# A change to a kernel

A Trainium2 kernel in Tile. Each change is traced through the code before it is run; then its result is given, and at the end why.

## The inputs

From the reference program:

~~~python
D_MODEL = 1024
BATCH = 1
SEQ = 1024
DEPTH = 1
ATTN_WIDTH = D_MODEL // 2
SSM_WIDTH = D_MODEL - ATTN_WIDTH
HEAD_DIM = 64
N_Q_HEADS = ATTN_WIDTH // HEAD_DIM
N_KV_HEADS = 2
Q_PER_KV = N_Q_HEADS // N_KV_HEADS
KV_WIDTH = N_KV_HEADS * HEAD_DIM
WINDOW = 128
BLOCK = 128
SSM_GROUP = 16
N_SSM_GROUPS = SSM_WIDTH // SSM_GROUP
STATE = 64
D_FF = 4 * D_MODEL
IN_WIDTH = ATTN_WIDTH + 2 * KV_WIDTH + SSM_WIDTH
N_MOD = 6
EPS = 1e-6
NEG_INF = -1e30
DT_MIN = 1e-3
DT_MAX = 1e-1
kernel_name = "hymba_swa_s5_sqrelu_adaln"
_drawn_inputs = setup_inputs
def setup_inputs(seed: int = 0) -> dict:
    key = jax.random.key(seed)
    ks = jax.random.split(key, 32)
    f32 = jnp.float32
    def nrm(k, shape, scale):
        return jax.random.normal(k, shape, f32) * scale
    def gain(k, shape):
        return 1.0 + 0.05 * jax.random.normal(k, shape, f32)
    L, G, P, C = DEPTH, N_SSM_GROUPS, STATE, SSM_GROUP
    n_idx = jnp.arange(P, dtype=f32)[None, None, :]
    return {
        "x": nrm(ks[0], (BATCH, SEQ, D_MODEL), 1.0),
        "c": nrm(ks[1], (BATCH, D_MODEL), 1.0),
        "w_ada": nrm(ks[2], (L, D_MODEL, N_MOD * D_MODEL), 0.5 * D_MODEL ** -0.5),
        "b_ada": nrm(ks[3], (L, N_MOD * D_MODEL), 0.02),
        "pre_mix_g": gain(ks[4], (L, D_MODEL)),
        "w_in": nrm(ks[5], (L, D_MODEL, IN_WIDTH), D_MODEL ** -0.5),
        "attn_sinks": nrm(ks[6], (L, N_Q_HEADS), 0.5),
        "lam_re": -0.5 * jnp.exp(0.05 * jax.random.normal(ks[7], (L, G, P), f32)),
        "lam_im": math.pi * n_idx + 0.01 * jax.random.normal(ks[8], (L, G, P), f32),
        "log_dt": jax.random.uniform(ks[9], (L, G), f32, math.log(DT_MIN), math.log(DT_MAX)),
        "b_re": nrm(ks[10], (L, G, P, C), (2.0 * C) ** -0.5),
        "b_im": nrm(ks[11], (L, G, P, C), (2.0 * C) ** -0.5),
        "c_re": nrm(ks[12], (L, G, C, P), (2.0 * P) ** -0.5 * 4.0),
        "c_im": nrm(ks[13], (L, G, C, P), (2.0 * P) ** -0.5 * 4.0),
        "d_skip": nrm(ks[14], (L, SSM_WIDTH), 1.0),
        "w_glu": nrm(ks[15], (L, SSM_WIDTH, SSM_WIDTH), SSM_WIDTH ** -0.5),
        "b_glu": nrm(ks[16], (L, SSM_WIDTH), 0.02),
        "attn_out_g": gain(ks[17], (L, ATTN_WIDTH)),
        "ssm_out_g": gain(ks[18], (L, SSM_WIDTH)),
        "w_out": nrm(ks[19], (L, D_MODEL, D_MODEL), D_MODEL ** -0.5),
        "post_mix_g": gain(ks[20], (L, D_MODEL)),
        "pre_mlp_g": gain(ks[21], (L, D_MODEL)),
        "w_mlp_in": nrm(ks[22], (L, D_MODEL, D_FF), D_MODEL ** -0.5),
        "w_mlp_out": nrm(ks[23], (L, D_FF, D_MODEL), D_FF ** -0.5),
        "post_mlp_g": gain(ks[24], (L, D_MODEL)),
    }
def setup_inputs(seed=0):
    import zlib
    import numpy as np
    out = dict(_drawn_inputs(seed))
    spreads = {}
    factors = {'pre_mix_g': 3.466,
     'attn_sinks': 3.321,
     'lam_re': 8.0,
     'b_glu': 8.0,
     'attn_out_g': 5.806,
     'ssm_out_g': 5.423,
     'post_mix_g': 3.548,
     'pre_mlp_g': 3.499,
     'post_mlp_g': 4.282}
    for name, (base, spread) in spreads.items():
        noise = np.random.default_rng([zlib.crc32(name.encode()), seed]).standard_normal(out[name].shape)
        drawn = base * np.exp(spread * noise) if base else spread * noise
        out[name] = __import__('jax').numpy.asarray(drawn.astype(out[name].dtype))
    for name, factor in factors.items():
        out[name] = (out[name] * factor).astype(out[name].dtype)
    return out
~~~

## The kernel

This version passes the check below. Parts that the changes do not touch are left out, as marked.

~~~python
import math
from contextlib import ExitStack
import concourse.bass as bass
import concourse.tile as tile
from concourse import mybir
from concourse._compat import with_exitstack
from concourse.masks import make_identity
F32 = mybir.dt.float32
F32R = mybir.dt.float32r
BF16 = mybir.dt.bfloat16
AF = mybir.ActivationFunctionType
ALU = mybir.AluOpType
AX = mybir.AxisListType
P = 128
D = 1024
S = 1024
NT = 8
KC = 8
FF = 4096
NF = FF // P
G = 32
CI = 16
NST = 64
W = 512
EPS = 1e-6
BIG = 1e31
SLOPES = [2.0 ** (-(h + 1)) for h in range(8)]
@with_exitstack
def tile_hymba(ctx: ExitStack, tc: tile.TileContext, x, c, w_ada, b_ada, pre_mix_g, w_in,
               attn_sinks, lam_re, lam_im, log_dt, b_re, b_im, c_re, c_im, d_skip, w_glu,
               b_glu, attn_out_g, ssm_out_g, w_out, post_mix_g, pre_mlp_g, w_mlp_in,
               w_mlp_out, post_mlp_g, out, dbg=None):
    nc = tc.nc
    V, A, PL, T, SY = nc.vector, nc.scalar, nc.gpsimd, nc.tensor, nc.sync
    x = x[0].rearrange("(c j) d -> j c d", j=NT)
    out = out[0].rearrange("(c j) d -> j c d", j=NT)
    w_ada, w_in, w_glu, w_out = w_ada[0], w_in[0], w_glu[0], w_out[0]
    w1, w2 = w_mlp_in[0], w_mlp_out[0]
    cp = ctx.enter_context(tc.tile_pool(name="const", bufs=1))
    sp = ctx.enter_context(tc.tile_pool(name="slots", bufs=1))
    pp = ctx.enter_context(tc.tile_pool(name="psum", bufs=1, space=bass.MemoryType.PSUM))
    dp = ctx.enter_context(tc.tile_pool(name="dram", bufs=1, space=bass.MemoryType.DRAM))
    cnt = [0]
    def nm(s):
        cnt[0] += 1
        return f"{s}_{cnt[0]}"
    def ct(shape, dt, name):
        return cp.tile(shape, dt, tag=name, name=nm(name))
    def slot(tag, shape, dt, name):
        return sp.tile(shape, dt, tag=tag, name=nm(name))
    NBANK = {"A": 4, "B": 2, "C": 1, "D": 1}
    def ps(tag, name="ps"):
        return pp.tile([P, 512], F32, tag=tag, name=nm(name), bufs=NBANK[tag])
    rot = [0]
    def psR(tags, name="pr"):
        rot[0] += 1
        return ps(tags[rot[0] % len(tags)], name)
    def mark(name):
        if dbg is not None and "_marks" in dbg:
            dbg["_marks"].append((name, nc.cur_bb.bb.instructions[-1].name))
    def bc(ap, axis, n):
        a = ap.unsqueeze(axis)
        sh = list(a.shape)
        sh[axis] = n
        return a.broadcast_to(sh)
    def f32(ap):
        return ap.bitcast(F32)
    def mm3(ps, lh, ll, rh, rl, first, last):
        T.matmul(ps, lh, rh, start=first, stop=False)
        T.matmul(ps, lh, rl, start=False, stop=False)
        T.matmul(ps, ll, rh, start=False, stop=last)
    def tt(e, o, a, b, op):
        e.tensor_tensor(o, a, b, op=op)
    MUL, ADD, SUB = ALU.mult, ALU.add, ALU.subtract
    vrow = slot("G2S", [P, P], F32, "vrow")
    SY.dma_start(vrow[0:8], c.rearrange("o (r f) -> (o r) f", f=P))
    ident = ct([P, P], F32, "ident")
    make_identity(nc, ident)
    prm = slot("S7", [G, 16, NST], F32, "prm")
    lam = prm[:, 0:2]
    ldt = ct([G, 1], F32, "ldt")
# ... lines 82 to 86 left out
    def small_loads():
        vrow = S5[:, 3840:3968]
        A.dma_start(vrow[0:8], pre_mlp_g.rearrange("o (r f) -> (o r) f", f=P))
        A.dma_start(vrow[8:12], b_glu.rearrange("o (r f) -> (o r) f", f=P))
        for kv in range(2):
            A.dma_start(vrow[12:16, kv * 64:kv * 64 + 64],
                        attn_out_g[0].rearrange("(k i d) -> k i d", k=2, i=4)[kv])
        A.dma_start(vrow[16:20], ssm_out_g.rearrange("o (r f) -> (o r) f", f=P))
        A.dma_start(dsk, d_skip[0].rearrange("(g c) -> g c", c=CI))
        A.dma_start(snk, attn_sinks[0].partition_broadcast(P))
    xn = [slot(f"B{8 + h}", [P, 4, D], F32, "xn") for h in range(2)]
    w_ada_k = w_ada.rearrange("(q p) (s k f) -> p q s k f", p=P, s=6, f=P)
    wur = slot("S4", [P, 2, 512], F32, "wur")
    ad = {}
    def pin(ins):
        tc.keep_in_program_order(ins)
    def load_x(j):
        pin(SY.dma_start(xn[j // 4][:, j % 4, :], x[j]))
    def load_k(k):
        ad[k] = []
        for q in range(2):
            a = slot((("S0", "S1"), ("S2", "S3"), ("S6", "G2S"))[k % 3][q], [P, 4, 2, P], F32, "ad")
            for s in range(2):
                pin(SY.dma_start(a[:, :, s, :], w_ada_k[:, 4 * q:4 * q + 4, s, k, :]))
            ad[k].append(a)
    def load_wu(k):
        pin(SY.dma_start(wur[:, k % 2], w_in[k * P:(k + 1) * P, 768:1280]))
    for j in range(4):
        load_x(j)
    pin(SY.dma_start(vrow[64:112], b_ada.rearrange("o (r f) -> (o r) f", f=P)))
    pin(SY.dma_start(vrow[112:120], pre_mix_g.rearrange("o (r f) -> (o r) f", f=P)))
    load_k(0)
    for k in range(2):
        load_wu(k)
    ones = ct([P, P], F32, "ones")
    V.memset(ones, 1.0)
    sgn = ct([P, 2], F32, "sgn")
    V.memset(sgn[0:64, 0:1], 1.0)
    V.memset(sgn[64:128, 0:1], -1.0)
    V.memset(sgn[0:64, 1:2], -1.0)
    V.memset(sgn[64:128, 1:2], 1.0)
    nhalf = ct([P, 16], F32, "nhalf")
    V.memset(nhalf, -0.5)
    junk = ct([P, D], BF16, "junk")
    vt = ct([P, 84], F32, "vt")
    cT, bT = vt[:, 0:8], vt[:, 8:56]
    g_mix, g_mlp, bglu, g_att, g_ssm = vt[:, 56:64], vt[:, 64:72], vt[:, 72:76], vt[:, 76:80], vt[:, 80:84]
    vps = ps("D")
    T.transpose(vps[:, 0:8], vrow[0:8], ident[0:8, 0:8])
    V.tensor_copy(cT, vps[:, 0:8])
    cact = ct([P, KC], F32, "cact")
    A.activation(cact, cT, AF.Tanh, scale=0.5)
    V.tensor_scalar(cact, cact, 0.5, 0.5, op0=MUL, op1=ADD)
    tt(V, cact, cact, cT, MUL)
    vps = ps("C", "vps")
    T.transpose(vps[:, 0:56], vrow[64:120], ident[64:120, 64:120])
    V.tensor_copy(vt[:, 8:64], vps[:, 0:56])
    bsc = ct([P, 2, KC], F32, "bsc")
    V.tensor_scalar(bsc[:, 0], bT[:, 8:16], 1.0, None, op0=ADD)
    V.tensor_scalar(bsc[:, 1], bT[:, 32:40], 1.0, None, op0=ADD)
    def rsqrt(o, i):
        PL.tensor_scalar(o, i, EPS, None, op0=ADD)
        tt(PL, o, o, nhalf[:, 0:1], ALU.pow)
    mark("SSM parameters")
    pb = prm[:, 2:8]
    dtc = ct([G, 2], F32, "dtc")
    hpi = ct([G, 1], F32, "hpi")
    def params0():
        V.memset(pb[:, 0], math.e)
        tt(PL, dtc[:, 0:1], pb[:, 0, 0:1], ldt, ALU.pow)
        V.tensor_scalar(dtc[:, 1:2], dtc[:, 0:1], 0.5, None, op0=MUL)
        A.activation(pb[:, 1], lam[:, 0], AF.Tanh, scale=dtc[:, 1:2])
        V.tensor_scalar(pb[:, 2], pb[:, 1], -1.0, 1.0, op0=MUL, op1=ADD)
        V.reciprocal(pb[:, 2], pb[:, 2])
        V.scalar_tensor_tensor(pb[:, 2], pb[:, 1], 1.0, pb[:, 2], op0=ADD, op1=MUL)
        V.tensor_scalar(pb[:, 3], lam[:, 1], dtc[:, 0:1], None, op0=MUL)
        MAGIC = 12582912.0
        C1, C2 = 6.28125, 0.0019350051879882812
        C3 = 2 * math.pi - C1 - C2
        V.tensor_scalar(pb[:, 4], pb[:, 3], 1.0 / (2 * math.pi), MAGIC, op0=MUL, op1=ADD)
        V.tensor_scalar(pb[:, 4], pb[:, 4], MAGIC, None, op0=SUB)
        for cc in (C1, C2, C3):
            V.scalar_tensor_tensor(pb[:, 3], pb[:, 4], -cc, pb[:, 3], op0=MUL, op1=ADD)
# ... lines 170 to 172 left out
        A.activation(pb[:, 5], pb[:, 3], AF.Sin)
        A.activation(pb[:, 4], pb[:, 4], AF.Sin, scale=-1.0, bias=hpi)
    par = ct([P, 4, G], F32, "par")
    fr, fi = par[:, 2], par[:, 3]
    def params1():
        pk = prm[:, 8:16].rearrange("p (o h) n -> p o h n", o=4)
# ... lines 179 to 184 left out
        tt(PL, q0, q0, q1, ADD)
        V.tensor_scalar(q2, ar_, -1.0, None, op0=ADD)
        tt(PL, pk[:, 2, 0], q2, lr, MUL)
        tt(PL, q1, ai_, li, MUL)
        tt(PL, pk[:, 2, 0], pk[:, 2, 0], q1, ADD)
        tt(PL, pk[:, 3, 0], ai_, lr, MUL)
        tt(PL, q1, q2, li, MUL)
        tt(PL, pk[:, 3, 0], pk[:, 3, 0], q1, SUB)
        V.reciprocal(q1, q0)
        for o in (2, 3):
            tt(PL, pk[:, o, 0], pk[:, o, 0], q1, MUL)
        V.tensor_copy(pk[:, :, 1], pk[:, :, 0])
        pps = ps("C", "pps")
        for o in range(4):
            T.transpose(pps[:, o * G:(o + 1) * G], pk[:, o].rearrange("p a b -> p (a b)"), ident[0:G, 0:G])
        V.tensor_copy(par, pps[:, 0:4 * G].rearrange("p (o g) -> p o g", o=4))
    mark("pre-mix norm")
    ms = ct([P, NT], F32, "ms")
    rr = ct([P, NT], F32, "rr")
    def norm_x(j):
        t = xn[j // 4][:, j % 4, :]
        A.activation(junk, t, AF.Square, scale=1.0 / 32.0, accum_out=ms[:, j:j + 1])
        rsqrt(rr[:, j:j + 1], ms[:, j:j + 1])
        if j != 2:
            V.tensor_scalar(t, t, rr[:, j:j + 1], None, op0=MUL)
        else:
            A.activation(t, t, AF.Copy, scale=rr[:, j:j + 1])
    def w_split(k):
        wr = wur[:, k % 2]
        A.activation(wuh[:, k, :], wr, AF.Copy)
        tt(PL, wul[:, k, :], wr, f32(wuh[:, k, :]), SUB)
    wuh = slot("B4", [P, KC, 512], F32R, "wuh")
    wul = slot("B5", [P, KC, 512], F32R, "wul")
    for j in range(4):
        norm_x(j)
        if j == 2:
            w_split(0)
    mark("SSM parameters 2")
    S5 = slot("B7", [P, 4096], F32, "s5")
    braw = S5[:, 0:1024].rearrange("p (v g c) -> p v g c", v=2, g=G)
    craw = S5[:, 1024:1536].rearrange("p (q n) -> p q n", q=4)
    def c_loads():
        for h in range(2):
            src = (c_re, c_im)[h][0]
            pin(SY.dma_start(craw[:, :, 64 * h:64 * h + 64], src.rearrange("(q g) c n -> (g c) q n", q=4)))
    bb = S5[:, 2048:3072].rearrange("p (v g c) -> p v g c", v=2, g=G)
    pw = ct([P, 2, 8, G], F32, "pw")
    tw = S5[:, 3584:3840].rearrange("p (s g) -> p s g", s=8)
    def cpow(w, n, E_):
        m = 1
        while m < n:
            a_r, a_i = bc(w[:, 0, m - 1], 1, m), bc(w[:, 1, m - 1], 1, m)
            b_r, b_i = w[:, 0, 0:m], w[:, 1, 0:m]
            o_r, o_i = w[:, 0, m:2 * m], w[:, 1, m:2 * m]
            t = tw[:, 0:m]
            tt(E_, o_r, b_r, a_r, MUL)
            tt(E_, t, b_i, a_i, MUL)
            tt(E_, o_r, o_r, t, SUB)
            tt(E_, o_i, b_r, a_i, MUL)
            tt(E_, t, b_i, a_r, MUL)
            tt(E_, o_i, o_i, t, ADD)
            m *= 2
    def b_loads():
        for h in range(2):
            src = (b_re, b_im)[h][0]
            pin(SY.dma_start(braw[64 * h:64 * h + 64, 0], src.rearrange("g p c -> p g c")))
    def params2():
        A.activation(braw[0:64, 1], braw[64:128, 0], AF.Copy, scale=-1.0)
        A.activation(braw[64:128, 1], braw[0:64, 0], AF.Copy)
        tb = S5[:, 3072:3584].rearrange("p (g c) -> p g c", g=G)
        frb, fib = bc(fr, 2, CI), bc(fi, 2, CI)
        tt(PL, bb[:, 0], braw[:, 0], frb, MUL)
        tt(PL, tb, braw[:, 1], fib, MUL)
        tt(PL, bb[:, 0], bb[:, 0], tb, ADD)
        tt(PL, bb[:, 1], braw[:, 1], frb, MUL)
        tt(PL, tb, braw[:, 0], fib, MUL)
        tt(PL, bb[:, 1], bb[:, 1], tb, SUB)
        V.tensor_copy(pw[:, :, 0], par[:, 0:2])
        cpow(pw, 8, PL)
    def vecs2():
        small_loads()
        vps = ps("C", "vps")
        T.transpose(vps[:, 0:20], S5[0:20, 3840:3968], ident[0:20, 0:20])
        V.tensor_copy(vt[:, 64:84], vps[:, 0:20])
        V.tensor_scalar(bgl, bglu, 0.5, None, op0=MUL)
        V.tensor_scalar(nsk, snk, -1.0, None, op0=MUL)
    bgl = ct([P, 4], F32, "bgl")
    nsk = ct([P, 8], F32, "nsk")
    Ft = slot("B6", [P, G, P], F32, "F")
    def f_group(qg):
        gs = slice(4 * qg, 4 * qg + 4)
        eq = S5[:, 3072:3584].rearrange("p (g s c) -> p g s c", g=4, s=8)
        e2 = S5[:, 3584:4096].rearrange("p (g s c) -> p g s c", g=4, s=8)
        shp = [P, 4, 8, CI]
        pwr = pw[:, 0, :, gs].rearrange("p s g -> p g s").unsqueeze(3).broadcast_to(shp)
        pwi = pw[:, 1, :, gs].rearrange("p s g -> p g s").unsqueeze(3).broadcast_to(shp)
        tt(PL, eq, bc(bb[:, 0, gs], 2, 8), pwr, MUL)
        tt(PL, e2, bc(bb[:, 1, gs], 2, 8), pwi, MUL)
        tt(V, eq, eq, e2, ADD)
        fps = ps("C", "fps")
        for g in range(4):
            T.transpose(fps[:, g * P:(g + 1) * P], eq[:, g].rearrange("p s c -> p (s c)"), ident)
        A.activation(Ft[:, gs].rearrange("p g n -> p (g n)"), fps, AF.Copy)
    mark("startup")
    G1 = ct([P, KC], F32, "G1")
    sh1 = ct([P, KC], F32, "sh1")
    hh = [slot(f"B{0 + h}", [P, KC, 512], F32R, "h1h") for h in range(2)]
    hl = [slot(f"B{2 + h}", [P, KC, 512], F32R, "h1l") for h in range(2)]
    acc1 = slot("G1S", [P, 2, 2, 2 * P], F32, "acc1")
    hf = slot("S5", [P, 2, 512], F32, "hf")
    ups = {}
    def u_step(j, k):
        if k == 0:
            ups[j] = ps("A", "u")
        h, o = j // 4, (j % 4) * P
        mm3(ups[j], hh[h][:, k, o:o + P], hl[h][:, k, o:o + P], wuh[:, k, :], wul[:, k, :],
            k == 0, k == KC - 1)
    def h_step(k, h):
        tp = ps("B", "xt")
        for jj in range(4):
            T.transpose(tp[:, jj * P:(jj + 1) * P], xn[h][:, jj, k * P:(k + 1) * P], ident)
        full = hf[:, k % 2]
        A.activation(full, tp, AF.Identity, scale=G1[:, k:k + 1], bias=sh1[:, k:k + 1])
        A.activation(hh[h][:, k, :], full, AF.Copy)
        tt(V, hl[h][:, k, :], full, f32(hh[h][:, k, :]), SUB)
    load_k(1)
    load_k(2)
    for k in range(KC):
# ... lines 313 to 320 left out
        if k == 7:
            for j in range(4, 8):
                load_x(j)
            c_loads()
        aps = ps("D", "aps")
        accs = [acc1[:, k % 2, q] for q in range(2)]
        for i in range(4):
            for q in range(2):
                src = ad[k][q][:, i].rearrange("p s f -> p (s f)")
                sc = cact[:, 4 * q + i:4 * q + i + 1]
                if i == 0:
                    A.activation(accs[q], src, AF.Copy, scale=sc)
                else:
                    V.scalar_tensor_tensor(accs[q], src, sc, accs[q], op0=MUL, op1=ADD)
        if k:
            tt(V, accs[0], accs[0], accs[1], ADD)
        for s in range(2):
            for q in range(1 if k else 2):
                T.matmul(aps[:, s:s + 1], accs[q][:, s * P:(s + 1) * P], ones[:, 0:1],
                         start=(q == 0), stop=(q == 1 or k > 0))
        V.tensor_scalar(sh1[:, k:k + 1], aps[:, 0:1], bT[:, k:k + 1], None, op0=ADD)
        V.scalar_tensor_tensor(G1[:, k:k + 1], aps[:, 1:2], bsc[:, 0, k:k + 1], g_mix[:, k:k + 1],
                               op0=ADD, op1=MUL)
# ... lines 344 to 357 left out
    def ada_acc(s, tag, raws, ld):
        acc = slot(tag, [P, D], F32, "macc")
        for q in range(KC):
            ab = slot(raws[q % len(raws)], [P, D], F32, "adm")
            ld(SY.dma_start(ab, w_ada_m[q, s]))
            if q == 0:
                V.tensor_scalar(acc, ab, cact[:, 0:1], None, op0=MUL)
            else:
                V.scalar_tensor_tensor(acc, ab, cact[:, q:q + 1], acc, op0=MUL, op1=ADD)
            yield acc
    G2 = ct([P, KC], F32, "G2")
    sh2 = ct([P, KC], F32, "sh2")
    RAWS = ("S3", "S6", "S7", "G2S")
    def mods2():
        for s in (3, 4):
            for acc in ada_acc(s, "G1S", RAWS, pin):
                yield
            mp = ps("D", "mp")
            for k in range(KC):
                T.matmul(mp[:, k:k + 1], acc[:, k * P:(k + 1) * P], ones[:, 0:1], start=True, stop=True)
            if s == 3:
                tt(V, sh2, mp[:, 0:KC], bT[:, 24:32], ADD)
            else:
                tt(V, G2, mp[:, 0:KC], bsc[:, 1], ADD)
                tt(V, G2, G2, g_mlp, MUL)
            yield
    def gate(s, tag, gain, raws, tmp_tag, ld):
        for acc in ada_acc(s, tag, raws, ld):
            yield
        brow = slot(tmp_tag, [1, D], F32, "brow")
        ld(SY.dma_start(brow, b_ada[:, s * D:(s + 1) * D]))
        tt(V, acc[0:1], acc[0:1], brow, ADD)
        gb = slot(tmp_tag, [P, D], F32, "gb")
        ld(SY.dma_start(gb, gain[0].partition_broadcast(P)))
        for h in range(2):
            gp = ps("D", "gp")
            sl = slice(h * 512, h * 512 + 512)
            T.matmul(gp, ones, acc[:, sl], start=True, stop=True)
            tt(V, gb[:, sl], gp, gb[:, sl], MUL)
        V.tensor_copy(acc, gb)
        gates[s] = acc
    gates = {}
    def background():
        yield from mods2()
        yield from gate(2, "G1S", post_mix_g, RAWS, "S3", pin)
    bg = background()
    def bg_steps(n):
        for _ in range(n):
            next(bg, None)
# ... lines 407 to 421 left out
    U = slot("B9", [P, G, P], F32, "U")
# ... lines 423 to 446 left out
    H = st[:, 512:768].rearrange("p (C g) -> p C g", g=G)
# ... lines 448 to 460 left out
    u1, u2 = st[:, 0:G], st[:, G:2 * G]
# ... lines 462 to 480 left out
        tg = S5[:, 3072:3968].rearrange("p (g s c) -> p g s c", g=8, s=7)
# ... lines 482 to 508 left out
    A.activation(Tt, bc(ident, 1, G), AF.Copy, scale=0.0)
# ... lines 510 to 514 left out
    for qg in range(8):
        p_ = qg % 3 == 0
        E_ = PL if p_ else V
# ... lines 518 to 535 left out
        wr = slot("S0", [P, KC, P], F32, "wr")
        whi = slot("S1", [P, KC, P], F32R, "whi")
        wlo = slot("S2", [P, KC, P], F32R, "wlo")
# ... lines 539 to 548 left out
        pq = [ps("A", "pq") for _ in range(2)]
# ... lines 550 to 579 left out
    AB = slot("B0", [P, 4, 1024], F32, "AB")
    SB = AB[:, 0:2].rearrange("p a (u i k) -> p (a u) i k", u=2, i=4)
    Vd = AB[:, 2].rearrange("p (n d) -> p n d", n=8)
    PB = slot("B1", [P, 4, 1024], F32, "PB")
# ... lines 584 to 587 left out
    before = AB[:, 3, 640:768]
# ... lines 589 to 599 left out
    V.tensor_scalar(dtab, rf, rc, None, op0=ADD)
    V.tensor_scalar(tmp, dtab, 0.0, None, op0=ALU.is_lt)
    V.scalar_tensor_tensor(tmp, dtab, 128.0, tmp, op0=ALU.is_ge, op1=ADD)
# ... lines 603 to 605 left out
        tp = ps("B", "vt")
# ... lines 607 to 613 left out
    def unit_heads(t, u):
        return t.rearrange("p (v t i) -> p t v i", v=2, t=2)[:, u % 2]
    def scores(u, hook=None):
# ... lines 617 to 621 left out
        sps = [ps("A", "sc") for _ in range(2)]
        sc = [sps[e // 2][:, 256 * (e % 2) + 128 * k0:256 * (e % 2) + 256] for e in range(4)]
        prev = None
        for i in range(2):
            for t in range(2):
                for kv in range(2):
# ... lines 628 to 634 left out
                    if prev is not None:
                        tc.add_manual_dep(ins.ins, prev.ins.name,
# ... lines 637 to 666 left out
    def probs_t(u):
        Sb = SB[:, u % 4]
        tp = ps("B", "pt")
        for i in range(4):
            T.transpose(tp[:, i * P:(i + 1) * P], Sb[:, i], ident)
        A.activation(PB[:, u % 3, 0:512], tp, AF.Copy)
        if u >= 2:
            e_ = u // 2 >= 8
            src = PB[:, u % 3, 0:512] if e_ else tp
            tt(PL if e_ else V, PB[:, u % 3, 512:1024].rearrange("p (i q) -> p i q", i=4),
               src.rearrange("p (i q) -> p i q", i=4), bc(before, 1, 4), MUL)
    def values(n):
        op = ps("A", "pv")
        for u in (2 * n, 2 * n + 1):
            PT = PB[:, u % 3]
# ... lines 682 to 703 left out
    def glu_w(m):
        wr = wgr[:, m % 2]
        wg = slot("S1", [P, 2, 4, P], F32R, "wg")
        whi, wlo = wg[:, 0], wg[:, 1]
        SY.dma_start(wr, w_glu_m[:, :, m, :])
        A.activation(whi, wr, AF.Copy)
        tt(V, wlo, wr, f32(whi), SUB)
        glw[m] = (whi, wlo)
    def glu(m, h):
        whi, wlo = glw[m]
        gp = ps("D", "gl")
        sl = slice(h * 512, h * 512 + 512)
        for k in range(4):
            mm3(gp, whi[:, k, :], wlo[:, k, :], zh[:, k, sl], zl[:, k, sl], k == 0, k == 3)
        sg = sgb[:, h]
        A.activation(sg, gp, AF.Tanh, scale=0.5, bias=bgl[:, m:m + 1])
        V.tensor_scalar(sg, sg, 0.5, 0.5, op0=MUL, op1=ADD)
        zs = zsb[:, h]
        tt(PL, zs, f32(zh[:, m, sl]), f32(zl[:, m, sl]), ADD)
        tt(PL, sg, sg, zs, MUL)
        A.activation(hd[1][h][:, 0, m], sg, AF.Copy)
        tt(V, hd[1][h][:, 1, m], sg, f32(hd[1][h][:, 0, m]), SUB)
        if m == 0:
            tt(PL, sss[:, sl], sg, sg, MUL)
        else:
            tt(PL, sg, sg, sg, MUL)
            tt(PL, sss[:, sl], sss[:, sl], sg, ADD)
    ra = ct([P, 16], F32, "ra")
    def rms(v, ss):
        rp = ps("D", "rp")
        o = ra[:, 8 * v:8 * v + 8]
        for j in range(NT):
            T.matmul(rp[:, j:j + 1], ss[:, j * P:(j + 1) * P], ones[:, 0:1], start=True, stop=True)
        V.tensor_scalar(o, rp[:, 0:8], 1.0 / W, EPS, op0=MUL, op1=ADD)
        tt(PL, o, o, nhalf[:, 0:8], ALU.pow)
    woh, wol, wor = {}, {}, {}
    def wout_load(v, i):
        wr = wor[v, i] = slot(("S0", "S3", "S1", "S2")[i], [P, D], F32, "wor")
        if v == 0:
            for kv in range(2):
                r0 = (kv * 4 + i) * 64
                SY.dma_start(wr[64 * kv:64 * kv + 64, :], w_out[r0:r0 + 64, :])
        else:
            SY.dma_start(wr, w_out[W + i * P:W + (i + 1) * P, :])
    def wout_hi(v, i):
        A.activation(woh[v][:, i, :], wor[v, i], AF.Copy, scale=(g_att, g_ssm)[v][:, i:i + 1])
    def wout_lo(v, i):
        if (v, i) in [(1, 1), (1, 3)]:
            PL.tensor_scalar(wor[v, i], wor[v, i], (g_att, g_ssm)[v][:, i:i + 1], None, op0=MUL)
            return PL.tensor_tensor(wol[v][:, i, :], wor[v, i], f32(woh[v][:, i, :]), op=SUB)
        return V.scalar_tensor_tensor(wol[v][:, i, :], wor[v, i], (g_att, g_ssm)[v][:, i:i + 1],
                                      f32(woh[v][:, i, :]), op0=MUL, op1=SUB)
    def wol0():
        wol[0] = slot("B5", [P, 4, D], F32R, "wol")
        for i in range(4):
            pin(wout_lo(0, i))
# ... lines 760 to 763 left out
    for n in range(8):
# ... lines 765 to 769 left out
        for u in (2 * n, 2 * n + 1):
            if u + 3 < 16:
                scores(u + 3, wol0 if u + 3 == 15 else None)
            probs_t(u)
        values(n)
# ... lines 775 to 777 left out
        if n == 4:
            rms(1, sss)
            woh[1] = slot("B8", [P, 4, D], F32R, "woh")
            wol[1] = slot("B7", [P, 4, D], F32R, "wol")
            woh[0] = slot("B6", [P, 4, D], F32R, "woh")
            for i in range(4):
                wout_load(1, i)
# ... lines 785 to 789 left out
    mark("output projection")
    h2h = [slot(("B0", "B2")[h], [P, KC, 512], F32R, "h2h") for h in range(2)]
    h2l = [slot(("B1", "B9")[h], [P, KC, 512], F32R, "h2l") for h in range(2)]
    xs = dp.tile([NT, P, D], F32, name="xs")
    m1s = ct([P, 4, NT], F32, "m1s")
    def h2_part(j, mx_):
        h, o = j // 4, (j % 4) * P
        full = slot("S3", [P, KC, P], F32, "h2f")
        for q in range(2):
            tp = psR("BC", "x2t")
            ks = slice(4 * q, 4 * q + 4)
            for i in range(4):
                k = 4 * q + i
                T.transpose(tp[:, i * P:(i + 1) * P], mx_[:, k * P:(k + 1) * P], ident)
            for i in range(4):
                k = 4 * q + i
                A.activation(full[:, k], tp[:, i * P:(i + 1) * P], AF.Identity, scale=G2[:, k:k + 1],
                             bias=sh2[:, k:k + 1])
            V.tensor_copy(h2h[h][:, ks, o:o + P], full[:, ks])
            tt(V, h2l[h][:, ks, o:o + P], full[:, ks], f32(h2h[h][:, ks, o:o + P]), SUB)
    mx = {}
    def po_half(j, v):
        h, o = j // 4, (j % 4) * P
        if v == 1:
            mx[j] = slot(("S6", "S7", "S1")[j % 3], [P, D], F32, "mix")
        for nh in range(2):
            sl = slice(nh * 512, nh * 512 + 512)
            p_ = ps("A", "po")
            for i in range(4):
                T.matmul(p_, hd[v][h][:, 0, i, o:o + P], woh[v][:, i, sl], start=i == 0, stop=False)
                T.matmul(p_, hd[v][h][:, 1, i, o:o + P], woh[v][:, i, sl], start=False, stop=False)
            for i in range(4):
                T.matmul(p_, hd[v][h][:, 0, i, o:o + P], wol[v][:, i, sl], start=False, stop=i == 3)
            if v == 1:
                A.activation(mx[j][:, sl], p_, AF.Copy, scale=ra[:, 8 + j:9 + j])
            else:
                V.scalar_tensor_tensor(mx[j][:, sl], p_, ra[:, j:j + 1], mx[j][:, sl], op0=MUL, op1=ADD)
    po_half(0, 1)
    po_half(1, 1)
    mark("rms, wout")
    rms(0, ssa)
    def rsqrt2(o, i0, i1):
        PL.tensor_scalar(o, i0, i1, EPS, op0=ADD, op1=ADD)
        tt(PL, o, o, nhalf[:, 0:1], ALU.pow)
    def residual(j):
        jc = slice(j, j + 1)
        xin = slot("S4", [P, D], F32, "xin")
        SY.dma_start(xin, x[j])
        mx_ = mx[j]
        if j < NT - 1:
            A.activation(junk, mx_, AF.Square, scale=1.0 / 32.0, accum_out=m1s[:, 0, jc])
            tt(PL, mx_, mx_, g1p, MUL)
            rsqrt(m1s[:, 1, jc], m1s[:, 0, jc])
            V.scalar_tensor_tensor(xin, mx_, m1s[:, 1, jc], xin, op0=MUL, op1=ADD)
            SY.dma_start(xs[j], xin)
            A.activation(junk, xin, AF.Square, scale=1.0 / 32.0, accum_out=m1s[:, 2, jc])
            rsqrt(m1s[:, 3, jc], m1s[:, 2, jc])
            V.tensor_scalar(mx_, xin, m1s[:, 3, jc], None, op0=MUL)
            return
        hv = [slice(0, 512), slice(512, 1024)]
        mg = slot("B8", [P, 4, D], F32, "mg")[:, 0]
        for e, sl in enumerate(hv):
            A.activation(junk[:, sl], mx_[:, sl], AF.Square, scale=1.0 / 32.0, accum_out=mls[:, e:e + 1])
            tt(V, mg[:, sl], mx_[:, sl], g1p[:, sl], MUL)
        rsqrt2(m1s[:, 1, jc], mls[:, 0:1], mls[:, 1:2])
        for e, sl in enumerate(hv):
            V.scalar_tensor_tensor(xin[:, sl], mg[:, sl], m1s[:, 1, jc], xin[:, sl], op0=MUL, op1=ADD)
            A.activation(junk[:, sl], xin[:, sl], AF.Square, scale=1.0 / 32.0, accum_out=mls[:, 2 + e:3 + e])
        SY.dma_start(xs[j], xin)
        rsqrt2(m1s[:, 3, jc], mls[:, 2:3], mls[:, 3:4])
        for sl in hv:
            V.tensor_scalar(mx_[:, sl], xin[:, sl], m1s[:, 3, jc], None, op0=MUL)
    mls = ct([P, 4], F32, "mls")
    for j in range(NT):
        if j >= 2:
            po_half(j, 1)
        po_half(j, 0)
        if j:
            h2_part(j - 1, mx[j - 1])
        residual(j)
    h2_part(NT - 1, mx[NT - 1])
    mark("MLP")
    acc = [slot(("B3", "B4")[h], [P, 4, D], F32, "facc") for h in range(2)]
    fr_ = slot("B8", [P, 4, S], F32, "ftmp")
    w1c = w1.rearrange("(k p) (c f) -> c p k f", p=P, f=P)
    w2c = w2.rearrange("(c p) d -> c p d", p=P)
    w1t = {}
    f2s = {}
    def mlp_w(ci):
        b = ci % 2
        wr = slot("S0", [P, KC, P], F32, "w1r")
        SY.dma_start(wr, w1c[ci])
        whi = slot(("S1", "S5")[b], [P, KC, P], F32R, "w1h")
        wlo = slot("S2" if b == 0 else ("G2S" if ci == 1 else "S4"), [P, KC, P], F32R, "w1l")
        A.activation(whi, wr, AF.Copy)
        tt(V, wlo, wr, f32(whi), SUB)
        w1t[ci] = (whi, wlo)
        t = f2s[ci] = slot("B0" if ci == NF - 1 else ("B7", "B6", "B5")[ci % 3], [P, 4, S], F32R, "f2w2")
        wr2 = slot("S3", [P, D], F32, "w2r")
        SY.dma_start(wr2, w2c[ci])
        A.activation(t[:, 2], wr2, AF.Copy)
        tt(V, t[:, 3], wr2, f32(t[:, 2]), SUB)
    def mlp_in(ci, h):
        b = ci % 2
        whi, wlo = w1t[ci]
        t = f2s[ci]
        sl = slice(h * 512, h * 512 + 512)
        p_ = ps("A", "fi")
        for k in range(KC):
            mm3(p_, whi[:, k, :], wlo[:, k, :], h2h[h][:, k, :], h2l[h][:, k, :], k == 0, k == KC - 1)
        r_, s_ = fr_[:, b, sl], fr_[:, 2 + b, sl]
        A.activation(r_, p_, AF.Relu)
        tt(PL, s_, r_, r_, MUL)
        A.activation(t[:, 0, sl], r_, AF.Square)
        tt(V, t[:, 1, sl], s_, f32(t[:, 0, sl]), SUB)
    m2s = ct([P, 4, NT], F32, "m2s")
    def mlp_out(cs, last):
        for j in range(NT):
            o = j * P
            cols = [slice(0, 512), slice(512, 1024)]
            if last:
                xin = slot(("S0", "S4", "S6", "S7")[j % 4], [P, D], F32, "xo")
                SY.dma_start(xin, xs[j])
                if j == NT - 1:
                    cols = [slice(0, 512), slice(512, 768), slice(768, 1024)]
            for e_, sl in enumerate(cols):
                p_ = psR("BBCD", "fo")[:, 0:sl.stop - sl.start]
                for e, ci in enumerate(cs):
                    t = f2s[ci]
                    mm3(p_, t[:, 0, o:o + P], t[:, 1, o:o + P], t[:, 2, sl], t[:, 3, sl], e == 0, e == len(cs) - 1)
                a = acc[j // 4][:, j % 4, sl]
                if cs[0] == 0:
                    A.activation(a, p_, AF.Copy)
                else:
                    tt(V, a, a, p_, ADD)
                if last:
                    A.activation(junk[:, sl], a, AF.Square, scale=1.0 / 32.0, accum_out=m2s[:, e_, j:j + 1])
                    ag = fr_[:, j % 4, sl]
                    tt(V if j == NT - 1 else PL, ag, a, g2p[:, sl], MUL)
            if last:
                r_ = m2s[:, 3, j:j + 1]
                if j == NT - 1:
                    tt(PL, m2s[:, 0, j:j + 1], m2s[:, 0, j:j + 1], m2s[:, 1, j:j + 1], ADD)
                rsqrt2(r_, m2s[:, 0, j:j + 1], m2s[:, len(cols) - 1, j:j + 1])
                for sl in cols[::-1]:
                    V.scalar_tensor_tensor(xin[:, sl], fr_[:, j % 4, sl], r_, xin[:, sl], op0=MUL, op1=ADD)
                    SY.dma_start(out[j][:, sl], xin[:, sl])
    mlp_w(0)
    mlp_w(1)
    for h in range(2):
        for ci in range(2):
            mlp_in(ci, h)
    for b in range(NF // 2 - 2):
        mlp_w(2 * b + 2)
        mlp_in(2 * b + 2, 0)
        mlp_in(2 * b + 2, 1)
        if b == 1:
            for _ in gate(5, "G2S", post_mlp_g, ("S6",), "S7", lambda i: i):
                pass
            g2p = gates[5]
        mlp_out([2 * b, 2 * b + 1], False)
        mlp_w(2 * b + 3)
        mlp_in(2 * b + 3, 0)
        mlp_in(2 * b + 3, 1)
    for ci in (NF - 2, NF - 1):
        mlp_w(ci)
        mlp_in(ci, 0)
        mlp_in(ci, 1)
    mlp_out([NF - 4, NF - 3, NF - 2, NF - 1], True)
_INS = ['x', 'c', 'w_ada', 'b_ada', 'pre_mix_g', 'w_in', 'attn_sinks', 'lam_re', 'lam_im', 'log_dt',
        'b_re', 'b_im', 'c_re', 'c_im', 'd_skip', 'w_glu', 'b_glu', 'attn_out_g', 'ssm_out_g', 'w_out',
        'post_mix_g', 'pre_mlp_g', 'w_mlp_in', 'w_mlp_out', 'post_mlp_g']
_OUTS = [((1, 1024, 1024), 'float32')]
def kernel(**inputs):
    import numpy as _np
    import concourse.bacc as _bacc
    import concourse.tile as _tile
    from concourse import mybir as _mybir
    from concourse.bass_utils import run_bass_kernel_spmd as _run
    nc = _bacc.Bacc("TRN2", target_bir_lowering=False, num_devices=1)
    arrays, args = {}, []
    for name in _INS:
        a = _np.ascontiguousarray(inputs[name])
        arrays[f"in_{name}_dram"] = a
        args.append(nc.dram_tensor(f"in_{name}_dram", a.shape, _mybir.dt.from_np(a.dtype), kind="ExternalInput").ap())
    for i, (shape, dtype) in enumerate(_OUTS):
        dt = _mybir.dt.from_np(_np.dtype(dtype))
        args.append(nc.dram_tensor(f"out_{i}_dram", shape, dt, kind="ExternalOutput").ap())
    with _tile.TileContext(nc, schedule_with_timeline_sim=True) as tc:
        tile_hymba(tc, *args)
    r = _run(nc, [arrays], core_ids=[0])
    got = tuple(r.results[0][f"out_{i}_dram"] for i in range(len(_OUTS)))
    return got[0]
~~~

## The check

Each version is built for the chip and then run in the instruction-level simulator with its race detector on. The run must end, and the outputs must be finite and agree with the reference within bounds. A version can fail by a data race, a semaphore race, a deadlock, NaN or inf, wrong values, a read of memory that it has not written, or a refusal by the build. The simulator fills memory that was never written with NaN and refuses most reads of bytes that still belong to an earlier tile. Tile gives a tile its slot at its first write; tiles of one tag take their slots in the order in which the code first writes them, while other ready work may be reordered; a deadlock over slots is found when the kernel is built.

## Change 1, to the kernel above

~~~diff
--- before.py
+++ after.py
@@ -127,7 +127,7 @@
     V.memset(sgn[64:128, 1:2], 1.0)
     nhalf = ct([P, 16], F32, "nhalf")
     V.memset(nhalf, -0.5)
-    junk = ct([P, D], BF16, "junk")
+    junk = slot("JK", [P, D], BF16, "junk")
     vt = ct([P, 84], F32, "vt")
     cT, bT = vt[:, 0:8], vt[:, 8:56]
     g_mix, g_mlp, bglu, g_att, g_ssm = vt[:, 56:64], vt[:, 64:72], vt[:, 72:76], vt[:, 76:80], vt[:, 80:84]
@@ -228,7 +228,7 @@
             src = (c_re, c_im)[h][0]
             pin(SY.dma_start(craw[:, :, 64 * h:64 * h + 64], src.rearrange("(q g) c n -> (g c) q n", q=4)))
     bb = S5[:, 2048:3072].rearrange("p (v g c) -> p v g c", v=2, g=G)
-    pw = ct([P, 2, 8, G], F32, "pw")
+    pw = slot("PW", [P, 2, 8, G], F32, "pw")
     tw = S5[:, 3584:3840].rearrange("p (s g) -> p s g", s=8)
     def cpow(w, n, E_):
         m = 1
@@ -860,102 +860,176 @@
         for sl in hv:
             V.tensor_scalar(mx_[:, sl], xin[:, sl], m1s[:, 3, jc], None, op0=MUL)
     mls = ct([P, 4], F32, "mls")
+    bg = gate(5, "G2S", post_mlp_g, ("S0",), "S2", lambda i: i)
     for j in range(NT):
+        for _ in range(2 if j else 0):
+            next(bg, None)
         if j >= 2:
             po_half(j, 1)
         po_half(j, 0)
         if j:
             h2_part(j - 1, mx[j - 1])
         residual(j)
+    for _ in bg:
+        pass
+    g2d = dp.tile([P, D], F32, name="g2d")
+    SY.dma_start(g2d, gates[5])
     h2_part(NT - 1, mx[NT - 1])
     mark("MLP")
-    acc = [slot(("B3", "B4")[h], [P, 4, D], F32, "facc") for h in range(2)]
-    fr_ = slot("B8", [P, 4, S], F32, "ftmp")
+    NP_ = NF // 2 - 2
+    acct = [slot(("B3", "B4", "B5")[h], [P, 2, 4, 512], F32, "facc") for h in range(3)]
+    acc = [acct[k // 2][:, k % 2] for k in range(6)]
     w1c = w1.rearrange("(k p) (c f) -> c p k f", p=P, f=P)
-    w2c = w2.rearrange("(c p) d -> c p d", p=P)
-    w1t = {}
-    f2s = {}
-    def mlp_w(ci):
-        b = ci % 2
-        wr = slot("S0", [P, KC, P], F32, "w1r")
-        SY.dma_start(wr, w1c[ci])
-        whi = slot(("S1", "S5")[b], [P, KC, P], F32R, "w1h")
-        wlo = slot("S2" if b == 0 else ("G2S" if ci == 1 else "S4"), [P, KC, P], F32R, "w1l")
-        A.activation(whi, wr, AF.Copy)
-        tt(V, wlo, wr, f32(whi), SUB)
-        w1t[ci] = (whi, wlo)
-        t = f2s[ci] = slot("B0" if ci == NF - 1 else ("B7", "B6", "B5")[ci % 3], [P, 4, S], F32R, "f2w2")
-        wr2 = slot("S3", [P, D], F32, "w2r")
-        SY.dma_start(wr2, w2c[ci])
-        A.activation(t[:, 2], wr2, AF.Copy)
-        tt(V, t[:, 3], wr2, f32(t[:, 2]), SUB)
-    def mlp_in(ci, h):
-        b = ci % 2
-        whi, wlo = w1t[ci]
-        t = f2s[ci]
-        sl = slice(h * 512, h * 512 + 512)
-        p_ = ps("A", "fi")
+    w2c = w2.rearrange("(c p) (l d) -> c p l d", p=P, l=2)
+    opt = [slot(f"B{6 + i}", [P, 2, 2, 2, 512], F32R, "ops") for i in range(3)]
+    op6 = [slot(("S6", "S7")[e], [P, 2, 512], F32R, "ops") for e in range(2)]
+    ops = [[opt[k // 2][:, k % 2, e] for e in range(2)] for k in range(6)] + [op6]
+    s0 = slot("S0", [P, 2, 512], F32, "ring")
+    rng = [slot(t, [P, 2, 512], F32, "ring") for t in ("G2S", "S4")]
+    ring = [rng[0][:, 0], rng[0][:, 1], s0[:, 1], slot("PW", [P, 512], F32, "ring"), rng[1][:, 0], rng[1][:, 1]]
+    w1r, tmpc = s0[:, 0].rearrange("p (k f) -> p k f", k=4), slot("JK", [P, 512], F32, "tmpc")
+    def raw(ci, h):
+        return ring[(4 * (ci // 2) + 2 * (ci % 2) + h) % 6]
+    w1t, w2t, f2s = {}, {}, {}
+    def mlp_w1(ci):
+        w1t[ci] = []
+        for g in (2 * ci, 2 * ci + 1):
+            t = slot("B7" if g == 3 else ("S2", "S5", "S1")[g % 3], [P, 2, 4, P], F32R, "w1")
+            SY.dma_start(w1r, w1c[ci][:, 4 * (g % 2):4 * (g % 2) + 4])
+            parts(t[:, 0], t[:, 1], w1r)
+            w1t[ci].append(t)
+    def mlp_w2(ci):
+        w2t[ci] = slot(("S3", "G1S")[ci % 2], [P, 2, 512], F32, "w2r")
+        SY.dma_start(w2t[ci], w2c[ci])
+    def mlp_in(ci, hs):
+        p_ = {h: ps("A", "fi") for h in hs}
         for k in range(KC):
-            mm3(p_, whi[:, k, :], wlo[:, k, :], h2h[h][:, k, :], h2l[h][:, k, :], k == 0, k == KC - 1)
-        r_, s_ = fr_[:, b, sl], fr_[:, 2 + b, sl]
-        A.activation(r_, p_, AF.Relu)
-        tt(PL, s_, r_, r_, MUL)
-        A.activation(t[:, 0, sl], r_, AF.Square)
-        tt(V, t[:, 1, sl], s_, f32(t[:, 0, sl]), SUB)
+            w = w1t[ci][k // 4]
+            for h in hs:
+                mm3(p_[h], w[:, 0, k % 4], w[:, 1, k % 4], h2h[h][:, k, :], h2l[h][:, k, :], k == 0, k == KC - 1)
+        for h in hs:
+            r_ = raw(ci, h)
+            A.activation(r_, p_[h], AF.Relu)
+            tt(PL, r_, r_, r_, MUL)
+    def parts(hi, lo, src):
+        A.activation(hi, src, AF.Copy)
+        tt(V, lo, src, f32(hi), SUB)
+    def combine(p):
+        def pt(k, e, src):
+            parts(ops[k][e][:, 0], ops[k][e][:, 1], src)
+        F11, F12, F21, F22 = [raw(2 * p + j, h) for h in range(2) for j in range(2)]
+        (B11, B12), (B21, B22) = [[w2t[2 * p + j][:, l] for l in range(2)] for j in range(2)]
+        for k, src in ((0, B11), (1, B21), (2, B22)):
+            pt(k, 1, src)
+        tt(PL, B11, B12, B11, SUB)
+        tt(PL, B12, B22, B12, SUB)
+        tt(PL, B22, B22, B11, SUB)
+        tt(PL, B21, B21, B22, SUB)
+        for k, src in ((5, B22), (4, B11), (6, B12), (3, B21)):
+            pt(k, 1, src)
+        for k, src in ((3, F22), (0, F11), (1, F12)):
+            pt(k, 0, src)
+        tt(PL, F22, F21, F22, ADD)
+        tt(PL, F21, F11, F21, SUB)
+        tt(PL, F11, F22, F11, SUB)
+        tt(PL, F12, F12, F11, SUB)
+        for k, src in ((5, F11), (4, F22), (6, F21), (2, F12)):
+            pt(k, 0, src)
+    VIA = ((0, 1), (1, 1), (5, 1), (4, 1), (6, 1), (2, 1), (3, 1))
+    seen = set()
+    def collect(p_, k, t, n):
+        a = acc[n][:, t]
+        if (n, t) not in seen:
+            seen.add((n, t))
+            A.activation(a, p_, AF.Copy)
+        elif (k, t) in VIA:
+            A.activation(tmpc, p_, AF.Copy)
+            tt(PL, a, a, tmpc, ADD)
+        else:
+            tt(V, a, a, p_, ADD)
+    def pair_out():
+        for k, into in ((0, (0, 1)), (1, (0,)), (5, (1,)), (4, (4,)), (6, (5,)), (2, (2,)), (3, (3,))):
+            (ah, al), (bh, bl) = [(o[:, 0], o[:, 1]) for o in ops[k]]
+            for t in range(4):
+                q = psR("BBCD", "fo")
+                sl = slice(t * P, (t + 1) * P)
+                mm3(q, ah[:, sl], al[:, sl], bh, bl, True, True)
+                for n in into:
+                    collect(q, k, t, n)
+    def join(t):
+        a11, u2, a12, a21, p5, u3 = [acc[n][:, t] for n in range(6)]
+        tt(PL, u3, u3, u2, ADD)
+        tt(V, a12, a12, u2, ADD)
+        tt(V, a12, a12, p5, ADD)
+        tt(PL, a21, a21, u3, ADD)
+        tt(PL, u3, u3, p5, ADD)
+        for j, l, o in ((t, 0, a11), (t, 1, a12), (t + 4, 0, a21), (t + 4, 1, u3)):
+            res[j, l] = o
+    res = {}
     m2s = ct([P, 4, NT], F32, "m2s")
-    def mlp_out(cs, last):
+    def plain(ci):
+        t = f2s[ci] = slot("B0" if ci == NF - 1 else ("B6", "B8", "B7")[ci % 4], [P, 4, S], F32R, "f2w2")
+        for h in range(2):
+            sl = slice(512 * h, 512 * h + 512)
+            parts(t[:, 0, sl], t[:, 1, sl], raw(ci, h))
+        parts(t[:, 2], t[:, 3], w2t[ci].rearrange("p l d -> p (l d)"))
+    def mlp_last(cs):
+        ag_ = slot("B2", [P, 4, S], F32, "ag")
+        junk = slot("JK", [P, D], BF16, "junk")
+        g2p = slot("S5", [P, D], F32, "g2p")
+        SY.dma_start(g2p, g2d)
         for j in range(NT):
             o = j * P
             cols = [slice(0, 512), slice(512, 1024)]
-            if last:
-                xin = slot(("S0", "S4", "S6", "S7")[j % 4], [P, D], F32, "xo")
-                SY.dma_start(xin, xs[j])
-                if j == NT - 1:
-                    cols = [slice(0, 512), slice(512, 768), slice(768, 1024)]
+            xin = slot(("S0", "S4", "S2", "S1")[j % 4], [P, D], F32, "xo")
+            SY.dma_start(xin, xs[j])
+            if j == NT - 1:
+                cols = [slice(0, 512), slice(512, 768), slice(768, 1024)]
             for e_, sl in enumerate(cols):
                 p_ = psR("BBCD", "fo")[:, 0:sl.stop - sl.start]
                 for e, ci in enumerate(cs):
                     t = f2s[ci]
                     mm3(p_, t[:, 0, o:o + P], t[:, 1, o:o + P], t[:, 2, sl], t[:, 3, sl], e == 0, e == len(cs) - 1)
-                a = acc[j // 4][:, j % 4, sl]
-                if cs[0] == 0:
-                    A.activation(a, p_, AF.Copy)
-                else:
-                    tt(V, a, a, p_, ADD)
-                if last:
-                    A.activation(junk[:, sl], a, AF.Square, scale=1.0 / 32.0, accum_out=m2s[:, e_, j:j + 1])
-                    ag = fr_[:, j % 4, sl]
-                    tt(V if j == NT - 1 else PL, ag, a, g2p[:, sl], MUL)
-            if last:
-                r_ = m2s[:, 3, j:j + 1]
-                if j == NT - 1:
-                    tt(PL, m2s[:, 0, j:j + 1], m2s[:, 0, j:j + 1], m2s[:, 1, j:j + 1], ADD)
-                rsqrt2(r_, m2s[:, 0, j:j + 1], m2s[:, len(cols) - 1, j:j + 1])
-                for sl in cols[::-1]:
-                    V.scalar_tensor_tensor(xin[:, sl], fr_[:, j % 4, sl], r_, xin[:, sl], op0=MUL, op1=ADD)
-                    SY.dma_start(out[j][:, sl], xin[:, sl])
-    mlp_w(0)
-    mlp_w(1)
+                l = sl.start // 512
+                a = res[j, l][:, sl.start - 512 * l:sl.stop - 512 * l]
+                tt(V, a, a, p_, ADD)
+                A.activation(junk[:, sl], a, AF.Square, scale=1.0 / 32.0, accum_out=m2s[:, e_, j:j + 1])
+                ag = ag_[:, j % 4, sl]
+                tt(V if j == NT - 1 else PL, ag, a, g2p[:, sl], MUL)
+            r_ = m2s[:, 3, j:j + 1]
+            if j == NT - 1:
+                tt(PL, m2s[:, 0, j:j + 1], m2s[:, 0, j:j + 1], m2s[:, 1, j:j + 1], ADD)
+            rsqrt2(r_, m2s[:, 0, j:j + 1], m2s[:, len(cols) - 1, j:j + 1])
+            for sl in cols[::-1]:
+                V.scalar_tensor_tensor(xin[:, sl], ag_[:, j % 4, sl], r_, xin[:, sl], op0=MUL, op1=ADD)
+                SY.dma_start(out[j][:, sl], xin[:, sl])
+    def pair_in(p):
+        for ci in (2 * p, 2 * p + 1):
+            mlp_w1(ci)
+            mlp_in(ci, (0, 1))
+    mlp_w1(0)
+    mlp_w1(1)
+    mlp_w2(0)
+    mlp_w2(1)
     for h in range(2):
         for ci in range(2):
-            mlp_in(ci, h)
-    for b in range(NF // 2 - 2):
-        mlp_w(2 * b + 2)
-        mlp_in(2 * b + 2, 0)
-        mlp_in(2 * b + 2, 1)
-        if b == 1:
-            for _ in gate(5, "G2S", post_mlp_g, ("S6",), "S7", lambda i: i):
-                pass
-            g2p = gates[5]
-        mlp_out([2 * b, 2 * b + 1], False)
-        mlp_w(2 * b + 3)
-        mlp_in(2 * b + 3, 0)
-        mlp_in(2 * b + 3, 1)
-    for ci in (NF - 2, NF - 1):
-        mlp_w(ci)
-        mlp_in(ci, 0)
-        mlp_in(ci, 1)
-    mlp_out([NF - 4, NF - 3, NF - 2, NF - 1], True)
+            mlp_in(ci, (h,))
+    for p in range(NP_):
+        combine(p)
+        mlp_w2(2 * p + 2)
+        mlp_w2(2 * p + 3)
+        pair_in(p + 1)
+        pair_out()
+    plain(NF - 4)
+    plain(NF - 3)
+    mlp_w2(NF - 2)
+    mlp_w2(NF - 1)
+    pair_in(NP_ + 1)
+    for t in range(4):
+        join(t)
+    plain(NF - 2)
+    plain(NF - 1)
+    mlp_last([NF - 4, NF - 3, NF - 2, NF - 1])
 _INS = ['x', 'c', 'w_ada', 'b_ada', 'pre_mix_g', 'w_in', 'attn_sinks', 'lam_re', 'lam_im', 'log_dt',
         'b_re', 'b_im', 'c_re', 'c_im', 'd_skip', 'w_glu', 'b_glu', 'attn_out_g', 'ssm_out_g', 'w_out',
         'post_mix_g', 'pre_mlp_g', 'w_mlp_in', 'w_mlp_out', 'post_mlp_g']
~~~

### Trace

1. Hunks.
 - `junk` moves from a constant to tag JK, and `pw` to tag PW.
 - `gate(5, ...)` moves into the output-projection loop, with raw tag S0, tmp tag S2 and accumulator G2S. Its result goes to DRAM `g2d`.
 - The MLP becomes a seven-product block scheme. `acct` is in B3/B4/B5, operands in B6/B7/B8/S6/S7, and ring halves in G2S/S0/PW/S4.
 - w1 tiles go to S2/S5/S1, with one in B7. w2 goes to S3/G1S.
 - The last four chunks use `plain` (B6/B8/B7/B0) and `mlp_last` (`ag_` B2, `g2p` S5).

2. Sizes. JK holds 1024 bf16 = 2048 B or 512 fp32 = 2048 B. PW holds 2·8·32·4 = 2048 B or 512·4 = 2048 B. Both replace constants of the same bytes. `acct` is 2·4·512·4 = 16384 B, as is `opt` with 2·2·2·512·4; the B tags already hold [P,4,1024] fp32. A w1 tile is 2·4·128·4 = 4096 B, which the S tags hold. No growth.

3. `gate(5)` inside the loop: do its slots still have later readers? j=0 makes no step; j=1..7 make 14 `next` calls. `ada_acc` yields 8 times and the ninth call runs to the end, so at j=5 the generator finishes, and `next(bg, None)` tolerates that. S0 and S2 last held `wor`, read by `wout_hi`/`wout_lo`; `wol0` is hooked at score 15, before the loop. Some of those calls are left out. None is S0, S2 or G2S; the tags of `hd` and the definition of `g1p` are left out, though `gate(2, "G1S", ...)` puts gates[2] in G1S. The PSUM tile "D" in it is released by its own multiply. Closed on the printed lines.

4. `g2d`: `SY.dma_start(g2d, gates[5])` comes before the first write of the G2S ring tile, which is the Relu of chunk 0, so the accumulator has no later reader. The read back is `SY.dma_start(g2p, g2d)`, on a pool tile as `xs` is, so the write-read pair carries a tracked dependency. `g2d` and `xs` do not share a DRAM buffer.

5. Tag orders, first writes against last reads.
 - JK: `junk` is last used in `residual(7)`, `tmpc` is first written in `pair_out`, and the new `junk` in `mlp_last` after the last `collect`.
 - PW: `pw` has its printed reads in `cpow` and `f_group`; other SSM readers are left out but precede the MLP.
 - S0: `s0` follows the gate's raws, and then xin.
 - G1S: w2 chunk 1 is loaded after `residual(7)`, the last reader of `g1p`.
 - S6/S7: mx[6] and mx[7] are last read in `h2_part`; op6 is first written in `combine(0)`.
 - B5: `wol[0]` is last read in `po_half(7, 0)`. B8: woh[1], then `mg`, then opt[2].

6. Does the w1 tile in B7 clash with opt[1], whose `slot` call is earlier? A slot is taken at the first write. w1 g=3 is written in `mlp_w1(1)`, read in `mlp_in(1, ...)` twice, and opt[1] is first written in `combine(0)` by `pt(2, 1, ...)`, later in code. The order is consistent, so there is no cycle.

7. w1 rotation: g=0 S2, 1 S5, 2 S1, 3 B7, 4 S5, 5 S1, 6 S2, 7 S5. g=4 needs g=1 released, whose readers are `mlp_in(0, (0,))` and `mlp_in(0, (1,))`, both issued before. A middle trip, ci=16, has g=32 in S1 (last g=29, ci=14) and g=33 in S2 (g=30, ci=15). At the end g=62 is S1 and g=63 is S2. All predecessors are read earlier. `w1r` is one buffer; its next DMA waits for `parts` as a tracked overwrite. `parts` is defined after `mlp_w1` but before any call.

8. Ring: the index is (2ci+h) mod 6. ci=0 gives 0,1; ci=1 gives 2,3; ci=2 gives 4,5; ci=3 gives 0,1. `pair_in(1)` follows `combine(0)`, so 0,1 are consumed by then. At the end `combine(13)` uses ci 26 (4,5) and 27 (0,1). `pair_in(14)` writes ci 28 (2,3) and 29 (4,5). `plain(28)` and `plain(29)` read them before ci 30 (0,1) and 31 (2,3). Chunk 31 reuses 2,3 only after `plain(28)`. Holds.

9. w2: p=13 loads chunks 28 and 29 after `combine(13)`, and `plain` reads them before 30 and 31 replace them in S3/G1S. The in-place GpSimd subtractions follow the `pt` reads in code, and Tile tracks the overwrite.

10. Algebra. F11, F12, F21, F22 are (half, chunk) blocks. The B lines give B11 := T1 = B12−B11, B12 := T3 = B22−B12, B22 := T2 = B22−T1, B21 := B21−T2. Before that B11, B21, B22 are saved as operands 0, 1, 2. The F lines give F22 := S1 = F21+F22, F21 := S3 = F11−F21, F11 := S2 = S1−F11, F12 := S4 = F12−S2, with F22, F11, F12 saved first to 3, 0, 1. The products are
 - 0 = A11·B11, 1 = A12·B21, 2 = S4·B22,
 - 3 = A22·(B21−T2), 4 = S1·T1, 5 = S2·T2, 6 = S3·T3.

 Accumulators: 0 = p0+p1 (C11), 1 = p0+p5 (U2), 2 = p2, 3 = p3, 4 = p4, 5 = p6. `join` makes u3 = p6+U2, a12 = p2+U2+p4, a21 = p3+u3, then u3+p4. Check on C21: F11·(T2+T3) is F11·B11 − F11·T1 + ..., the standard Winograd form with the sign of the fourth product turned, which a21 adds. All four blocks match, and `res` places a21 and u3 at rows t+4.

11. `collect`: k=0 comes first and writes n=0 and n=1 by copy. Every other n has one k, copied at p=0. The `seen` key (n,t) covers 24 pieces, so no accumulator is read unwritten. The VIA path copies PSUM through ScalarE to `tmpc` and adds on GpSimd from SBUF. The PSUM page says GpSimd cannot touch PSUM; `tt(PL, a, a, tmpc, ADD)` obeys, as does `tt(PL, r_, r_, r_, MUL)` after the Relu. VectorE adds have one PSUM input.

12. Matmuls: ah slices are [128,128] and bh [128,512], giving 512 fp32, one bank. `mm3(..., True, True)` starts on the first and stops on the third. In `mlp_in` two groups are open together, in two different A banks out of 4, so the first_mm clearing described by the Trainium skill's PSUM page touches one group only. A tiles are released by their Relu.

13. Tail: tags B6, B8, B7 for 28, 29, 30 and B0 for 31. opt tiles are last read in the last `pair_out`; B0 (h2h[0]) in `mlp_in(31, ...)`; `ag_` in B2 likewise. xin tags S0, S4, S2, S1 follow ring and w1 readers. For j=7, `sl` 512:768 maps to l=1, columns 0:256. `plain` covers all four quarters of f2w2. `join` runs before the last V adds, and those chunks are not in the products.

14. Values: the additions in the block scheme enlarge intermediates modestly, and each operand is split hi/lo again after its fp32 sum, so the precision of `mm3` is kept.

15. Weighing. No fault found. The riskiest new access is the w1 tile in B7 ahead of opt[1]; it is closed by `combine(0)` coming after both `mlp_in(1, ...)` calls. Left-out holders of G2S, S0 and S2 during the output projection stay a small doubt. The forecast is a pass.

Verdict before the run: it passes the check (chance of passing: 86 in 100).

### Result

The version passed the check.

## Why change 1 passed

A near version deadlocked:

~~~text
DeadlockException: Deadlock detected!
Tile f2w2_988_8261 (needed by I-8266, InstDMACopy from kernel.py::978) is waiting for a slot of tag 'B0' of pool 'slots' (bufs=1); all of that tag's slots are held by h2h_327_2803.
Tile xo_991_8272 (needed by I-8273, InstDMACopy from kernel.py::988) is waiting for a slot of tag 'S0' of pool 'slots' (bufs=1); all of that tag's slots are held by ring_431_3613.
Tile w1l_435_3619 (needed by I-3620, InstTensorTensor from kernel.py::73) is waiting for a slot of tag 'S2' of pool 'slots' (bufs=1); all of that tag's slots are held by w1r_434_3616.
[cut]
~~~

From that version to this one (the hunks that bear on the fault; 4 others are left out):

~~~diff
--- before.py
+++ after.py
@@ -885,58 +885,55 @@
     op6 = [slot(("S6", "S7")[e], [P, 2, 512], F32R, "ops") for e in range(2)]
     ops = [[opt[k // 2][:, k % 2, e] for e in range(2)] for k in range(6)] + [op6]
-    rng = [slot(t, [P, 2, 512], F32, "ring") for t in ("S3", "G1S", "G2S", "S0")]
-    ring = [rng[0][:, 0], rng[0][:, 1], rng[1][:, 0], rng[1][:, 1], rng[2][:, 1], rng[3][:, 1]]
-    tmpc, B12 = rng[2][:, 0], rng[3][:, 0]
+    s0 = slot("S0", [P, 2, 512], F32, "ring")
+    rng = [slot(t, [P, 2, 512], F32, "ring") for t in ("G2S", "S4")]
+    ring = [rng[0][:, 0], rng[0][:, 1], s0[:, 1], slot("PW", [P, 512], F32, "ring"), rng[1][:, 0], rng[1][:, 1]]
+    w1r, tmpc = s0[:, 0].rearrange("p (k f) -> p k f", k=4), slot("JK", [P, 512], F32, "tmpc")
     def raw(ci, h):
         return ring[(4 * (ci // 2) + 2 * (ci % 2) + h) % 6]
-    w1t, f2s = {}, {}
+    w1t, w2t, f2s = {}, {}, {}
     def mlp_w1(ci):
-        b = ci % 2
-        whi = slot(("S1", "S5")[b], [P, KC, P], F32R, "w1h")
-        tg = "S2" if b == 0 else ("B7" if ci == 1 else "S4")
-        wr = slot(tg, [P, KC, P], F32, "w1r")
-        SY.dma_start(wr, w1c[ci])
-        A.activation(whi, wr, AF.Copy)
-        wlo = slot(tg, [P, KC, P], F32R, "w1l")
-        tt(V, wlo, wr, f32(whi), SUB)
-        w1t[ci] = (whi, wlo)
-    def mlp_in(ci, h):
-        whi, wlo = w1t[ci]
-        p_ = ps("A", "fi")
+        w1t[ci] = []
+        for g in (2 * ci, 2 * ci + 1):
+            t = slot("B7" if g == 3 else ("S2", "S5", "S1")[g % 3], [P, 2, 4, P], F32R, "w1")
+            SY.dma_start(w1r, w1c[ci][:, 4 * (g % 2):4 * (g % 2) + 4])
+            parts(t[:, 0], t[:, 1], w1r)
+            w1t[ci].append(t)
+    def mlp_w2(ci):
+        w2t[ci] = slot(("S3", "G1S")[ci % 2], [P, 2, 512], F32, "w2r")
+        SY.dma_start(w2t[ci], w2c[ci])
+    def mlp_in(ci, hs):
+        p_ = {h: ps("A", "fi") for h in hs}
         for k in range(KC):
-            mm3(p_, whi[:, k, :], wlo[:, k, :], h2h[h][:, k, :], h2l[h][:, k, :], k == 0, k == KC - 1)
-        r_ = raw(ci, h)
-        A.activation(r_, p_, AF.Relu)
-        tt(PL, r_, r_, r_, MUL)
+            w = w1t[ci][k // 4]
+            for h in hs:
+                mm3(p_[h], w[:, 0, k % 4], w[:, 1, k % 4], h2h[h][:, k, :], h2l[h][:, k, :], k == 0, k == KC - 1)
+        for h in hs:
+            r_ = raw(ci, h)
+            A.activation(r_, p_[h], AF.Relu)
+            tt(PL, r_, r_, r_, MUL)
     def parts(hi, lo, src):
         A.activation(hi, src, AF.Copy)
         tt(V, lo, src, f32(hi), SUB)
-    def hi_lo(k, e, src=None):
-        o = ops[k][e]
-        parts(o[:, 0], o[:, 1], f32(o[:, 1]) if src is None else src)
     def combine(p):
+        def pt(k, e, src):
+            parts(ops[k][e][:, 0], ops[k][e][:, 1], src)
         F11, F12, F21, F22 = [raw(2 * p + j, h) for h in range(2) for j in range(2)]
-        E_ = [dict(P=PL, V=V)[c] for c in "PPVPPPVP"]
-        lo = lambda k, e: f32(ops[k][e][:, 1])
-        B11, B21, B22 = lo(0, 1), lo(1, 1), lo(2, 1)
-        for o, j, l in ((B11, 0, 0), (B21, 1, 0), (B12, 0, 1), (B22, 1, 1)):
-            SY.dma_start(o, w2c[2 * p + j, :, l, :])
-        tt(E_[4], lo(4, 1), B12, B11, SUB)
-        hi_lo(0, 1)
-        tt(E_[6], lo(6, 1), B22, B12, SUB)
-        tt(E_[5], lo(5, 1), B22, lo(4, 1), SUB)
-        tt(E_[7], lo(3, 1), B21, lo(5, 1), SUB)
-        hi_lo(1, 1)
-        for k in (5, 4, 6, 2, 3):
-            hi_lo(k, 1)
-        hi_lo(0, 0, F11)
-        hi_lo(1, 0, F12)
-        tt(E_[0], lo(4, 0), F21, F22, ADD)
-        tt(E_[1], lo(5, 0), lo(4, 0), F11, SUB)
-        tt(E_[2], lo(6, 0), F11, F21, SUB)
-        tt(E_[3], lo(2, 0), F12, lo(5, 0), SUB)
-        for k in (5, 4, 6, 2):
-            hi_lo(k, 0)
-        hi_lo(3, 0, F22)
+        (B11, B12), (B21, B22) = [[w2t[2 * p + j][:, l] for l in range(2)] for j in range(2)]
+        for k, src in ((0, B11), (1, B21), (2, B22)):
+            pt(k, 1, src)
+        tt(PL, B11, B12, B11, SUB)
+        tt(PL, B12, B22, B12, SUB)
+        tt(PL, B22, B22, B11, SUB)
+        tt(PL, B21, B21, B22, SUB)
+        for k, src in ((5, B22), (4, B11), (6, B12), (3, B21)):
+            pt(k, 1, src)
+        for k, src in ((3, F22), (0, F11), (1, F12)):
+            pt(k, 0, src)
+        tt(PL, F22, F21, F22, ADD)
+        tt(PL, F21, F11, F21, SUB)
+        tt(PL, F11, F22, F11, SUB)
+        tt(PL, F12, F12, F11, SUB)
+        for k, src in ((5, F11), (4, F22), (6, F21), (2, F12)):
+            pt(k, 0, src)
     VIA = ((0, 1), (1, 1), (5, 1), (4, 1), (6, 1), (2, 1), (3, 1))
     seen = set()
~~~

The place most easily broken is the staging of w1 in `mlp_w1`: a raw block is loaded, rounded, and subtracted from while the result is written. Tags of pool "slots" have one buffer (`bufs=1`), and a tile's slot frees only when its readers are done.

The near version put both ends of that subtraction in one tag. `wr = slot(tg, ...)` and `wlo = slot(tg, ...)` share `tg`, and `tt(V, wlo, wr, f32(whi), SUB)` is the first write of `wlo` and a read of `wr`. The instruction needs the slot it must itself release. The message names this pair: `w1l_435_3619`, needed by I-3620, an InstTensorTensor, waits for tag 'S2', held by `w1r_434_3616`. The 'B0' and 'S0' entries are later work, likely stuck behind it.

Here `w1r` is `s0[:, 0]` in tag S0, while `t` takes B7, S2, S5 or S1. In `parts(t[:, 0], t[:, 1], w1r)` the ScalarE copy is the first write of `t` and takes its slot, and the subtraction then writes the other half of that owned tile; both read `w1r` from another tag, so no instruction waits on its own release. Reusing `w1r` is an overwrite inside one live tile, which Tile orders. The single buffer comes from the code, slot at first write from the check's rules, the cycle from the message. The near version never became a program, so chip behaviour is not run.

The trace in hindsight. The right outcome came with the decisive point only half stated. Steps 1 and 7 place the w1 tiles in S2/S5/S1/B7, and step 7 says "`w1r` is one buffer", but no step checks that source and destination of the subtraction have different tags. Step 15 ranks the B7 reuse as riskiest; its argument stands, but it is not what the near run broke on.

Step 10's check "F11·(T2+T3) is F11·B11 − F11·T1 + ..." is false. T2+T3 is B11+2·(B22−B12), and in C21 the F11 coefficient is B11−T2+T3, which is 0. The assignment of products it defends is right.

Step 3 rested partly on left-out holders of G2S, S0 and S2; the pass settles that doubt for the build and simulator.

To carry over. When a change stages tiles through single-buffer tags, check for each instruction that first writes a tile whether it also reads the tile now holding that tag's slot; if it does, it waits on itself.
